# A change to a kernel

A Trainium2 kernel in raw Bass. Each change is traced through the code before it is run; then its result is given, and at the end why.

## The inputs

From the reference program:

~~~python
D_MODEL = 1024
BATCH = 1
SEQ = 256
DEPTH = 2
CHUNK = 64
HG_HEADS = 4
HG_DK = 128
HG_W = HG_HEADS * HG_DK
RET_HEADS = 4
RET_DK = 128
RET_DV = 256
RET_QK = RET_HEADS * RET_DK
RET_V = RET_HEADS * RET_DV
ML_HEADS = 4
ML_DK = 128
ML_DV = 256
ML_QK = ML_HEADS * ML_DK
ML_V = ML_HEADS * ML_DV
CONV_W = 4
D_FF = 4 * D_MODEL
EPS = 1e-6
GATE_CAP = 15.0
ROPE_BASE = 10000.0
N_EVEN = (DEPTH + 1) // 2
N_ODD = DEPTH // 2
EVEN_IN = 4 * HG_W + 2 * RET_QK + 2 * RET_V
EVEN_OUT = HG_W + RET_V
ODD_IN = 2 * ML_QK + 2 * ML_V + 2 * ML_HEADS
DEPTH_2 = 1
N_HEADS_ATTN = 8
HEAD_DIM = 64
ATTN_WIDTH = N_HEADS_ATTN * HEAD_DIM
MOBA_BLOCK = 256
MOBA_TOPK = 3
Q_CHUNK = 32
ROPE_THETA = 500000.0
ROT_DIM = HEAD_DIM // 4
CONV_WIDTH = 512
CONV_K = 3
N_BRANCH = 2
IN_COLS = 3 * ATTN_WIDTH + 3 * CONV_WIDTH + N_BRANCH * D_MODEL
N_GROUPS = 4
EXPERTS_PER_GROUP = 8
N_EXPERTS = N_GROUPS * EXPERTS_PER_GROUP
TOPK_IN_GROUP = 2
D_EXPERT = 512
MOE_BLOCK = 128
N_MOD = 6
def setup_inputs(seed=0):
    out = dict(first_inputs(seed))
    for name, value in second_inputs(seed + 1).items():
        if name != "x":
            out[name + "_2"] = value
    return out
def setup_inputs(seed=0):
    import zlib
    import numpy as np
    out = dict(_drawn_inputs(seed))
    spreads = {}
    factors = {'hg_lower_bound': 2.865,
     'od_conv_b': 6.742,
     'b_ada_2': 5.265,
     'g_norm1_2': 8.0,
     'g_norm2_2': 35.877,
     'g_q_2': 64.0,
     'g_k_2': 64.0,
     'conv_b_2': 64.0,
     'b_rg_2': 64.0,
     'b_re_2': 64.0,
     'w_pa_2': 3.709}
    for name, (base, spread) in spreads.items():
        noise = np.random.default_rng([zlib.crc32(name.encode()), seed]).standard_normal(out[name].shape)
        drawn = base * np.exp(spread * noise) if base else spread * noise
        out[name] = __import__('jax').numpy.asarray(drawn.astype(out[name].dtype))
    for name, factor in factors.items():
        out[name] = (out[name] * factor).astype(out[name].dtype)
    return out
~~~

## The kernel

This version passes the check below. Parts that the changes do not touch are left out, as marked.

~~~python
from contextlib import ExitStack
import numpy as np
import concourse.bass as bass
from concourse import mybir
F32 = mybir.dt.float32
ALU = mybir.AluOpType
ACT = mybir.ActivationFunctionType
AX = mybir.AxisListType
P = 128
T = 256
TT = T // P
D = 1024
KT = D // P
FF = 4096
EPS = 1e-6
NB = 512
CH = 64
HG_D = 128
RV_D = 256
QK = 128
AH, AD = 8, 64
NE, NG, EG, DE = 32, 4, 8, 512
GCAP = 15.0
SLOTS = 3
WSLOTS = 4
BW = 4096
BIG = 1.0e30
EV_IN, EV_OUT = 10, 3
MLP_B = 2 * (FF // NB)
OD_IN, OD_OUT = 6, 2
IN2, PA, PB, WO = 10, 1, 1, 2
B_EV_IN = 0
B_EV_OUT = B_EV_IN + EV_IN
B_MLP0 = B_EV_OUT + EV_OUT
B_OD_IN = B_MLP0 + MLP_B
B_OD_OUT = B_OD_IN + OD_IN
B_MLP1 = B_OD_OUT + OD_OUT
B_IN2 = B_MLP1 + MLP_B
B_PA = B_IN2 + 8
B_PB = B_IN2 + 10
B_IN2_AT = [B_IN2 + b for b in (0, 1, 2, 3, 4, 5, 6, 7, 9, 11)]
B_WO = B_IN2 + IN2 + PA + PB
B_MOE = B_WO + WO
ADA = 6
C_ID = 0
C_TRI = C_ID + P
C_CAU = C_TRI + P
C_NEG = C_CAU + P
C_SEL = C_NEG + 3 * P
C_CS2 = C_SEL + 4 * P
C_FIRST = C_CS2 + 4 * 8
C_ONE = C_FIRST + 8
C_PLACE = C_ONE + P
C_STEP = C_PLACE + 64
C_KEEP = C_STEP + 8
M_LEV = 0
M_DEC = M_LEV + 8 * P
M_CS = M_DEC + 4 * 3 * P
M_END = M_CS + 4 * 64
R_G = 0
R_CW = 32
R_CB = 64
R_G1, R_G2 = 72, 80
R_CW2 = 88
R_CB2 = 100
R_C = 104
R_END = 112
PROJ_BLOCKS = ([B_EV_IN + b for b in range(EV_IN)] + [B_OD_IN + b for b in range(OD_IN)]
               + B_IN2_AT)
SEVEN = ([B_EV_IN + b for b in (1, 2, 3, 8, 9)] + [B_OD_IN + b for b in (1, 2, 3, 5)]
         + B_IN2_AT[1:])
SUM_BUFS = ((0, 2, 3), (3, 0, 2), (2, 3, 0))
MIX_EV = [(6, 0, 1536, 0), (7, 1, 1536, 0), (4, 0, 4096, 4), (5, 0, 4608, 8), (6, 1, 4096, 4), (7, 1, 4608, 8)]
MIX_OD = [(4, 0, 2048, 0), (6, 1, 2048, 0), (5, 0, 2560, 4), (7, 1, 2560, 4)]
Y_BLOCKS = [B_EV_OUT + EV_OUT - 1, B_OD_OUT + OD_OUT - 1]
NGRP = FF // NB
AR_END = 14592
CAP = 32
GRP = 4
QUADS = NE // GRP
QB = 3 * GRP
MOE_BLOCKS = QUADS * QB
MOE_SLOTS = (6, 7, 3, 1, 9, 5, 4, 2, 0, 8)
NSLOT = len(MOE_SLOTS)
def moe_block_slot(j):
    return MOE_SLOTS[j % NSLOT]
def moe_fulls(j):
    return len([i for i in range(j) if moe_block_slot(i) == moe_block_slot(j)])
LAST_SLOTS = tuple(moe_block_slot(j) for j in range(MOE_BLOCKS - GRP, MOE_BLOCKS))
def moe_slot_fills(s):
    return len([i for i in range(MOE_BLOCKS) if moe_block_slot(i) == s])
def ring_fulls(s):
    return len([b for b in range(B_MOE) if b % SLOTS == s]) if s < SLOTS else 0
def shape_constants():
    i = np.arange(P)
    s, t = i[:, None], i[None, :]
    keep = np.zeros((P, C_KEEP), np.float32)
    keep[:, C_ID:C_ID + P] = s == t
    keep[:, C_TRI:C_TRI + P] = (s <= t) & (s // CH == t // CH)
    keep[:, C_CAU:C_CAU + P] = s <= t
    neg = np.where(t > s, -BIG, 0.0)
    keep[:, C_NEG:C_NEG + P] = neg
    keep[:, C_NEG + 2 * P:C_NEG + 3 * P] = neg
    for h in range(4):
        keep[h, C_SEL + h * P:C_SEL + (h + 1) * P] = 1.0
    pos = np.arange(T, dtype=np.float32)
    half = 8
    inv = (500000.0 ** (-np.arange(0, 2 * half, 2, dtype=np.float32) / np.float32(2 * half))).astype(np.float32)
    ang = (pos[:, None] * inv[None, :]).astype(np.float32)
    for tt in range(TT):
        keep[:, C_CS2 + tt * 8:C_CS2 + tt * 8 + 8] = np.cos(ang[tt * P:(tt + 1) * P])
        keep[:, C_CS2 + 16 + tt * 8:C_CS2 + 16 + tt * 8 + 8] = np.sin(ang[tt * P:(tt + 1) * P])
    keep[:, C_FIRST:C_FIRST + 8] = np.arange(8, 0, -1)
    keep[:, C_ONE:C_ONE + P] = 1.0
    keep[:, C_PLACE:C_PLACE + 64] = np.arange(1, 65)
    keep[:, C_STEP:C_STEP + T // CAP] = np.arange(T // CAP) * CAP + 0.5
    mix = np.zeros((P, M_END), np.float32)
    mix[:, M_LEV:M_LEV + P] = s == t
    for n in range(7):
        m = 1 << n
        mix[:, M_LEV + (n + 1) * P:M_LEV + (n + 2) * P] = (
            (s // (2 * m) == t // (2 * m)) & (s // m % 2 == 0) & (t // m % 2 == 1))
    for h in range(4):
        lg = np.log1p(-np.exp2(-5.0 - h))
        at = M_DEC + h * 3 * P
        diag = np.where(s <= t, np.exp(lg * (t - s)), 0.0)
        mix[:, at:at + P] = diag
        mix[:, at + P:at + 2 * P] = np.exp(lg * (t + P - s))
        mix[:, at + 2 * P:at + 3 * P] = diag
    inv = (10000.0 ** (-np.arange(64, dtype=np.float32) / np.float32(64))).astype(np.float32)
    ang = (pos[:, None] * inv[None, :]).astype(np.float32)
    for tt in range(TT):
        mix[:, M_CS + tt * 64:M_CS + tt * 64 + 64] = np.cos(ang[tt * P:(tt + 1) * P])
        mix[:, M_CS + 128 + tt * 64:M_CS + 128 + tt * 64 + 64] = np.sin(ang[tt * P:(tt + 1) * P])
    return keep, mix
def block_program(nc, A, out):
    ctx = ExitStack()
    with ctx:
        sems = {}
        def sem(name):
            if name not in sems:
                sems[name] = ctx.enter_context(nc.semaphore(name))
            return sems[name]
        def sb(name, *shape):
            return ctx.enter_context(nc.sbuf_tensor(name, list(shape), F32))
        def sb_i(name, *shape):
            return ctx.enter_context(nc.sbuf_tensor(name, list(shape), mybir.dt.int32))
        X = sb("x_rows", P, TT, D)
        XH = sb("normalised", P, TT * D + KT * T)
        XN = XH[:, 0:TT * D].rearrange("p (t n) -> p t n", t=TT)
        HT = XH[:, TT * D:TT * D + KT * T].rearrange("p (k t) -> p k t", k=KT)
        PR = sb("proj_rows", P, TT, 10 * NB)
        W = sb("weights", P, WSLOTS, BW)
        AR = sb("arena", P, AR_END)
        GA = sb("ga_rows", P, 2, D)
        CK = sb("constants", P, C_KEEP)
        GC = sb("g_cols", P, R_END)
        BC = sb("b_ada_cols", P, 48)
        MC = sb("mod_cols", P, 4, KT)
        GM = sb("gain_cols", P, 2, KT)
        ST = sb("stats", P, 256)
        HN = sb("head_gains", P, 128 + 256 + 256 + 128)
        RB = sb("router_bias", P, NG + NE)
        WR = sb("router_weights", P, KT, NG + NE)
        WG = sb("gate_weights", P, KT, 8)
        G4 = sb("gate_bias", 4, 4)
        PS = ctx.enter_context(nc.psum_tensor("PS", [P, 8, NB], F32))
        GB = PR[:, 0, 0:D]
        def ar(at, *shape):
            n = int(np.prod(shape))
            v = AR[:, at:at + n]
            if len(shape) == 1:
                return v
            names = "abcd"[:len(shape)]
            return v.rearrange(f"p ({' '.join(names)}) -> p {' '.join(names)}",
                               **{c: k for c, k in zip(names[:-1], shape[:-1])})
        K1 = 1024
        QT, KTT, BT = ar(0, 4, T), ar(K1, 4, T), ar(2 * K1, 4, T)
        EX = [ar((3 + i) * K1, K1) for i in range(2)]
        QS = [ar((5 + i) * K1, 4, T) for i in range(2)]
        KS = [ar((7 + i) * K1, 4, T) for i in range(2)]
        SC = ar(9 * K1, 8, P)
        TMP = ar(10 * K1, K1)
        ROWS = ar(9 * K1, 2 * P)
        S01 = ar(11 * K1, 4, P)
        MX = ar(11 * K1 + 512, M_END)
        LB = ar(3 * K1, 3, 512)
        BO = ar(10 * K1, 512)
        LF = ar(5 * K1, 2, 512)
        RR = XN[:, :, :]
        RT = ar(0, 8, T)
        PT = ar(2 * K1, 4, 3 * P)
        HB = ar(4 * K1, 2 * K1)
        YT = ar(8 * K1, 12, T)
        CR = ar(11 * K1, 8 * (T + 3))
        CRv = CR.rearrange("p (a b) -> p a b", a=8)
        CT = ar(0, 8, T)
        HBW = ar(6 * K1, 4, 3 * P)
        GR = AR[0:4, 4 * K1:6 * K1].rearrange("p (a b) -> p a b", a=8)
        T2 = ar(0, 8, T)
        AS = ar(2 * K1, AH, 3 * P)
        APT = ar(5 * K1, 24, P)
        UT = ar(8 * K1, 4 * (T + 2))
        UTv = UT.rearrange("p (a b) -> p a b", a=4)
        BGT = ar(9 * K1 + 16, 4, T)
        YBT = ar(10 * K1 + 16, 4, T)
        YAT = ar(11 * K1 + 16, 4, T)
        YA = ar(12 * K1 + 16, 2, 512)
        MT = ar(0, 8, T)
        HID = ar(0, 4 * NGRP, T)
        S2 = ar(8 * K1, 2 * NGRP, P)
        S3 = ar(10 * K1, 2 * NGRP, P)
        S4 = ar(12 * K1, 2 * NGRP, P)
        PRF = PR[:, :, :].rearrange("p a b -> p (a b)")
        AC = PRF[:, 2 * K1:5 * K1].rearrange("p (a b) -> p a b", a=ADA)
        AW = PRF[:, 6 * K1:10 * K1].rearrange("p (k n) -> p k n", k=KT)
        def quarter(v):
            return v.rearrange("p (k n) -> p k n", k=2)
        def product_sums(m):
            t3, t2, t4 = [W[:, SLOTS, i * K1:(i + 1) * K1].rearrange("p (k n) -> p k n", k=4)
                          for i in (SUM_BUFS[m % 3][0], 1, SUM_BUFS[m % 3][1])]
            return t2, t3, t4
        def row_sums(b):
            at = (GA[:, :, :].rearrange("p a b -> p (a b)"), PR[:, 1, 3072:5120],
                  XH[:, 0:TT * D])[(b >= B_OD_IN) + (b >= B_IN2)]
            return [at[:, i * 512:(i + 1) * 512].rearrange("p (k t) -> p k t", k=4) for i in range(4)]
        def part_rows(b):
            i = b % 2
            if b >= B_IN2_AT[7]:
                return ar(2 * K1 + (B_IN2_AT.index(b) % 2) * K1, K1)
            if b >= B_IN2:
                return PR[:, i, 4096:5120]
            if b >= B_OD_IN:
                return PR[:, 0, 3072 + i * K1:3072 + (i + 1) * K1]
            if b >= B_EV_IN + 8:
                return ar((3 + 2 * i) * K1, K1)
            return PR[:, i, 4096:5120]
        T2W = [quarter(W[:, SLOTS, i * K1:(i + 1) * K1]) for i in range(2)]
        T3W = [quarter(W[:, SLOTS, (2 + i) * K1:(3 + i) * K1]) for i in range(2)]
        T4W = [quarter(PRF[:, K1:2 * K1]), quarter(PRF[:, 5 * K1:6 * K1])]
        YA1 = HT[:, 0:2, :].rearrange("p k t -> p (k t)")
        YSQ = [HT[:, 4:8, :].rearrange("p k t -> p (k t)"), PRF[:, K1:2 * K1]]
        CWC, SEL, RK = [HN[:, i * TT * NE:(i + 1) * TT * NE].rearrange("p (t e) -> p t e", t=TT) for i in range(3)]
        H2R = ar(0, TT, D)
        LT = PRF[0:NG + NE, 2 * BW + D + 640:2 * BW + D + 640 + T]
        XG = X[:, 0, :].rearrange("p (k t) -> p k t", k=KT)
        SGU, HIDR = X[:, 1, 0:NB], X[:, 1, NB:D]
        HIDT = GA[:, 0, 0:NB].rearrange("p (k t) -> p k t", k=4)
        SWT = GA[:, 0, NB:NB + T]
        SEL1 = GA[:, 0, NB + T:D].rearrange("p (t e c) -> p t e c", t=TT, e=GRP)
        SELW = HN[:, 512:768].rearrange("p (t e c) -> p t e c", t=TT, e=GRP)
        YSB = PRF[:, 2 * BW:2 * BW + D]
        RNDS = sb_i("rounds", P, 1)
        CS = ST[:, 104:112]
        IDN = CK[:, C_ID:C_ID + P]
        ONE = CK[:, C_ONE:C_ONE + P]
        def colb(ap, n):
            return ap.unsqueeze(2).to_broadcast([P, ap.shape[1], n])
        def midb(ap, n):
            return ap.unsqueeze(1).to_broadcast([P, n, ap.shape[1]])
        def moe_slot(j):
            s = moe_block_slot(j)
            if s < WSLOTS:
                return W[:, s, :]
            if s < WSLOTS + 2:
                return PRF[:, (s - WSLOTS) * BW:(s - WSLOTS + 1) * BW]
            if s == WSLOTS + 4:
                return XH[:, 0:BW]
            if s == WSLOTS + 5:
                return AR[:, 2 * K1:2 * K1 + BW]
            at = AR_END - (WSLOTS + 4 - s) * BW
            return AR[:, at:at + BW]
        def rounds(eng):
            eng.wait_ge(sem("rounds"), 1)
            return eng.value_load(RNDS[0:1, 0:1], min_val=1, max_val=T // CAP)
        def slot_of(b):
            return b % SLOTS
        def fulls(b):
            return 16 * (b // SLOTS + 1)
        def n_type(w, at):
            return w[:, bass.ds(at, NB)].rearrange("(k p) n -> p k n", p=P)
        def k_type(w, at):
            return w[bass.ds(at, NB), :].rearrange("(k p) n -> p k n", p=P)
        def wn(s):
            return W[:, s, :].rearrange("p (k n) -> p k n", k=KT)
        def wk(s):
            return W[:, s, :].rearrange("p (k n) -> p k n", k=4)
        ROW_LOADS = [(R_G + 8 * (2 * l + i), 0, A["norm_g"][l, 2 * i].rearrange("(k p) -> k p", p=P))
                     for l in range(2) for i in range(2)]
        ROW_LOADS += [
            (R_CW, 0, A["od_conv_w"][0].rearrange("j (k p) -> (j k) p", p=P)),
            (R_CB, 0, A["od_conv_b"].rearrange("a (k p) -> (a k) p", p=P)),
            (R_G1, 0, A["g_norm1_2"].rearrange("a (k p) -> (a k) p", p=P)),
            (R_G2, 0, A["g_norm2_2"].rearrange("a (k p) -> (a k) p", p=P)),
            (R_CW2, 0, A["conv_w_2"][0].rearrange("j (k p) -> (j k) p", p=P)),
            (R_CB2, 0, A["conv_b_2"].rearrange("a (k p) -> (a k) p", p=P)),
            (R_C, 0, A["c_2"].rearrange("a (k p) -> (a k) p", p=P)),
            (0, P, A["b_ada_2"].rearrange("a (k p) -> (a k) p", p=P)),
        ]
        def row_loads(queue, loads):
            for at, col, src in loads:
                queue.dma_start(ROWS[at:at + src.shape[0], col:col + P], src).then_inc(sem("rows_in"), 16)
        def small_loads(ld):
            ld("head_in", HN[:, 0:128], A["ev_hg_norm_g"][0].partition_broadcast(P))
            ld("head_in", HN[:, 128:384], A["ev_ret_norm_g"][0].partition_broadcast(P))
            ld("head_in", HN[:, 384:640], A["od_ml_norm_g"][0].partition_broadcast(P))
            ld("head_in", HN[:, 640:704], A["g_q_2"][0].partition_broadcast(P))
            ld("head_in", HN[:, 704:768], A["g_k_2"][0].partition_broadcast(P))
            ld("router_in", RB[:, 0:NG], A["b_rg_2"][0].partition_broadcast(P))
            ld("router_in", RB[:, NG:NG + NE], A["b_re_2"][0].partition_broadcast(P))
            ld("router_in", WR[:, :, 0:NG], A["w_rg_2"][0].rearrange("(k p) n -> p k n", p=P))
            ld("router_in", WR[:, :, NG:NG + NE], A["w_re_2"][0].rearrange("(k p) n -> p k n", p=P))
            ld("gate_in", WG[:, :, :], A["od_w_in"][0, :, 6 * NB:6 * NB + 8].rearrange("(k p) n -> p k n", p=P))
            for g in range(2):
                ld("gate_in", G4[:, g:g + 1], A["od_gate_b"][0, g].rearrange("(h a) -> h a", a=1))
        block = ctx.enter_context(nc.Block())
        @block.sync
        def _(sp):
            def load(b, src):
                s = slot_of(b)
                if b >= SLOTS:
                    sp.wait_ge(sem("block_used"), b - SLOTS + 1)
                sp.dma_start(W[:, s, :].rearrange("p (k n) -> p k n", n=src.shape[2]), src)\
                  .then_inc(sem(f"slot{s}_full"), 16)
            xv = A["x"][0].rearrange("(t p) n -> p t n", p=P)
            sp.dma_start(IDN, A["keep"][:, 0:P]).then_inc(sem("const_in"), 16)
            for tt in range(TT):
                sp.dma_start(X[:, tt, :], xv[:, tt, :]).then_inc(sem(f"x{tt}_in"), 16)
            def ld(name, dst, src):
                sp.dma_start(dst, src).then_inc(sem(name), 16)
            w1f = A["w1_2"][0].rearrange("e d f -> (e d) f")
            w3f = A["w3_2"][0].rearrange("e d f -> (e d) f")
            w2f = A["w2_2"][0].rearrange("e d f -> (e d) f")
            def expert_load(j):
                q, kind, x = j // QB, j % QB // GRP, j % GRP
                e = q * GRP + x
                src = (w1f[e * D:(e + 1) * D], w3f[e * D:(e + 1) * D], w2f[e * DE:(e + 1) * DE])[kind]
                sp.dma_start(moe_slot(j), src.rearrange("(p k) n -> p (k n)", p=P))\
                  .then_inc(sem(f"slot{moe_block_slot(j)}_full"), 16)
            for b in range(EV_IN):
                load(B_EV_IN + b, n_type(A["ev_w_in"][0], b * NB))
                if b == 0:
                    ld("lb_in", LB, A["hg_lower_bound"].partition_broadcast(P))
                elif b == 2:
                    row_loads(nc.sync, ROW_LOADS[1:])
                    ld("mix_in", MX, A["mix"])
                    ld("mix_in", CK[:, P:C_KEEP], A["keep"][:, P:C_KEEP])
                elif b == 3:
                    small_loads(ld)
            for b in range(EV_OUT):
                load(B_EV_OUT + b, k_type(A["ev_w_out"][0], b * NB))
            def mlp_loads(l, base):
                w1, w2 = A["mlp_w1"][l], A["mlp_w2"][l]
                for b in range(MLP_B):
                    if b < NGRP:
                        load(base + b, n_type(w1, b * NB))
                    else:
                        load(base + b, k_type(w2, (b - NGRP) * NB))
                    if l == 0 and b == 2:
                        ld("ga_in", GA[:, 0, :], A["b_ada_2"][0, 2 * D:3 * D].partition_broadcast(P))
                        ld("ga_in", GA[:, 1, :], A["b_ada_2"][0, 5 * D:6 * D].partition_broadcast(P))
                    if 3 <= b < 3 + ADA:
                        j = ADA * l + b - 3
                        sp.wait_ge(sem("ada_free"), j + 1)
                        sp.dma_start(AW, n_type(A["w_ada_2"][0], j * NB)).then_inc(sem("ada_full"), 16)
            mlp_loads(0, B_MLP0)
            for b in range(OD_IN):
                load(B_OD_IN + b, n_type(A["od_w_in"][0], b * NB))
            for b in range(OD_OUT):
                load(B_OD_OUT + b, k_type(A["od_w_out"][0], b * NB))
            mlp_loads(1, B_MLP1)
            for b in range(8):
                load(B_IN2_AT[b], n_type(A["w_in_2"][0], b * NB))
            load(B_PA, k_type(A["w_pa_2"][0], 0))
            load(B_IN2_AT[8], n_type(A["w_in_2"][0], 8 * NB))
            load(B_PB, k_type(A["w_pb_2"][0], 0))
            load(B_IN2_AT[9], n_type(A["w_in_2"][0], 9 * NB))
            for b in range(WO):
                load(B_WO + b, k_type(A["w_o_2"][0], b * NB))
            def slot_free(j, before):
                sp.wait_ge(sem("block_used"), before + (B_MOE + (j - NSLOT) // GRP * GRP + GRP))
            def last_load(x, half):
                e, at = NE - GRP + x, slice(half * NB, (half + 1) * NB)
                src = w2f[e * DE:(e + 1) * DE].rearrange("(p k) n -> p k n", p=P)
                dst = moe_slot(MOE_BLOCKS - GRP + x).rearrange("p (k n) -> p k n", k=4)
                sp.dma_start(dst[:, :, at], src[:, :, at]).then_inc(sem(f"last{half}_full"), 16)
            def round_loads(first, before):
                for j in range(first, MOE_BLOCKS - GRP):
                    if j >= NSLOT:
                        slot_free(j, before)
                    expert_load(j)
                for x in range(GRP):
                    slot_free(MOE_BLOCKS - GRP + x, before)
                    last_load(x, 0)
                for x in range(GRP):
                    last_load(x, 1)
            sp.wait_ge(sem("block_used"), B_PB + 1)
            expert_load(0)
            expert_load(1)
            sp.wait_ge(sem("block_used"), B_IN2_AT[9] + 1)
            expert_load(2)
            expert_load(3)
            sp.wait_ge(sem("part_sum"), len(SEVEN))
            expert_load(4)
            sp.wait_ge(sem("merged"), 2)
            expert_load(5)
            sp.wait_ge(sem("mg_T"), 3)
            expert_load(6)
            for c in range(2):
                sp.wait_ge(sem("block_used"), B_WO + c + 1)
                expert_load(7 + c)
            sp.wait_ge(sem("h2_raw"), 4)
            expert_load(9)
            round_loads(NSLOT, 0)
            n_rounds = rounds(sp)
            with sp.If(n_rounds > 1):
                with sp.Fori(1, n_rounds) as r:
                    sp.wait_ge(sem("block_used"), r * MOE_BLOCKS + B_MOE)
                    round_loads(0, r * MOE_BLOCKS)
            out_v = out[0].rearrange("(t p) n -> p t n", p=P)
            for half in range(2):
                at = slice(half * NB, (half + 1) * NB)
                for tt in range(TT):
                    sp.wait_ge(sem(f"x_final{tt}"), half + 1)
                    sp.dma_start(out_v[:, tt, at], X[:, tt, at]).then_inc(sem("out_stored"), 16)
            sp.wait_ge(sem("out_stored"), 64)
        @block.gpsimd
        def _(pool):
            powers = [0]
            def power(a, b, n, name, count):
                powers[0] += 1
                pool.wait_ge(sem(name), count)
                nc.gpsimd.tensor_scalar(ST[:, a:b], ST[:, a:b], 1.0 / n, EPS, ALU.mult, ALU.add)\
                    .then_inc(sem("mean_ready"), 1)
                pool.wait_ge(sem("mean_ready"), powers[0])
                nc.gpsimd.tensor_tensor(ST[:, a:b], ST[:, a:b], ST[:, 192:192 + b - a], ALU.pow)\
                    .then_inc(sem("rstd_ready"), 1)
            def mean_power(at, other, name, count):
                powers[0] += 1
                pool.wait_ge(sem(name), count)
                more = EPS if other is None else ST[:, other:other + 1]
                nc.gpsimd.tensor_scalar(ST[:, at:at + 1], ST[:, at:at + 1], more, 0.0 if other is None else EPS,
                                        ALU.add, ALU.add).then_inc(sem("mean_ready"), 1)
                pool.wait_ge(sem("mean_ready"), powers[0])
                nc.gpsimd.tensor_tensor(ST[:, at:at + 1], ST[:, at:at + 1], ST[:, 192:193], ALU.pow)\
                    .then_inc(sem("rstd_ready"), 1)
            def norm_powers(n):
                mean_power(0, None, "x_sq", 3 * n + 1)
                mean_power(1, 4, "x_sq", 3 * n + 3)
            def y_powers(r):
                mean_power(2, None, "y_sq", 3 * r + 1)
                mean_power(3, 5, "y_sq", 3 * r + 3)
            def gains(r, name, count):
                pool.wait_ge(sem(name), count)
                nc.gpsimd.dma_start(GB, A["norm_g"][r // 2, 1 + 2 * (r % 2)].partition_broadcast(P))\
                    .then_inc(sem("gain_in"), 16)
# ... lines 457 to 473 left out
            def rope_step(out_, in0, in1, op):
                nc.gpsimd.tensor_tensor(out_, in0, in1, op).then_inc(sem("rope_step"), 1)
                steps[0] += 1
                pool.wait_ge(sem("rope_step"), steps[0])
# ... lines 478 to 510 left out
            def quad(bank, srcs):
                for j, s in enumerate(srcs):
                    last = nc.tensor.transpose(PS[:, bank, j * P:(j + 1) * P], s, IDN)
                return last
            def transpose_stream(n, warm=0):
                for q in range(4):
                    tt, half = q // 2, q % 2
                    if q == 2:
                        keep_warm(7, warm)
                    if half == 0:
                        pe.wait_ge(sem("xn_ready"), 2 * n + tt + 1)
                    quad(4 + q, [XN[:, tt, (4 * half + j) * P:(4 * half + j + 1) * P] for j in range(4)])\
                        .then_inc(sem("xT_ready"), 1)
            def keep_warm(bank, n):
                for _ in range(n):
                    mm(PS[:, bank, :], IDN, CK[:, 0:NB], start=True, stop=True)
            def open_rows(tt):
                for half in range(2):
                    mm(PS[:, 2 * tt + half, :], IDN, X[:, tt, half * NB:(half + 1) * NB],
                       start=True, stop=False, skip_group_check=True)
# ... lines 531 to 555 left out
                def product(at, lhs, rhs, first):
                    for k in range(4):
                        last = mm(at, lhs[:, k, :], rhs[:, k, :], start=(first and k == 0), stop=(k == 3),
                                  skip_group_check=not first)
                    return last
# ... lines 561 to 577 left out
            def modulation(l):
                pe.wait_ge(sem("ada_sum"), ADA * (l + 1))
                pe.wait_ge(sem("y_rows"), 3 * l + 1)
                for j in range(4):
                    for n in range(4):
                        mm(PS[:, 7, 4 * j + n:4 * j + n + 1], AC[:, j, n * P:(n + 1) * P], ONE[:, 0:1],
                           start=True, stop=True)
                for j in range(2):
                    last = mm(PS[:, j, :], ONE, AC[:, 4 + j, :], start=True, stop=True)
                last.then_inc(sem("mod_raw"), 1)
# ... lines 588 to 590 left out
                def step(tt, kk, n):
                    return mm(PS[:, bank + 2 * tt + n, :], lhs[:, k0 + kk, tt * P:(tt + 1) * P],
                              wk(s)[:, kk, n * NB:(n + 1) * NB],
                              start=(first and kk == 0), stop=(last_k and kk == 3))
# ... lines 595 to 611 left out
            def idle_products(n, rhs):
                for _ in range(n):
                    mm(PS[:, 3, 0:rhs.shape[1]], IDN, rhs, start=True, stop=True)
# ... lines 615 to 697 left out
            def mixed_T(quads, ready, values_):
                for (bank, tt, col, _), value in zip(quads, values_):
                    pe.wait_ge(sem(ready), value)
                    quad(bank, [PR[:, tt, col + j * P:col + (j + 1) * P] for j in range(4)])\
                        .then_inc(sem("mix_T_raw"), 1)
            def scores(lhs, waits):
                for h in range(4):
                    pe.wait_ge(sem(waits[h][0]), waits[h][1])
                    mm(PS[:, 4 + h, 0:T], lhs[:, 4 + h, 0:P], lhs[:, h, 0:T], start=True, stop=True)
                    mm(PS[:, 4 + h, T:T + P], lhs[:, 4 + h, P:T], lhs[:, h, P:T], start=True, stop=True)\
                        .then_inc(sem("score_raw"), 1)
# ... lines 709 to 751 left out
                def product(bank, g, lhs, k0, rows, rhs):
                    for i in range(2):
                        last = mm(PS[:, bank, :], lhs[:, k0 + i, rows], rhs[:, i, :],
                                  start=(g == 0 and i == 0), stop=(g == NGRP - 1 and i == 1))
                    if g == NGRP - 1 and bank < 6:
                        last.then_inc(sem("y_part"), 1)
                    return last
# ... lines 759 to 834 left out
            def logits(h):
                pr = slice(64 * (h % 2), 64 * (h % 2) + 64)
                bank = 4 + h % 4
                if h >= 4:
                    pe.wait_ge(sem("at_s"), h - 3)
                mm(PS[:, bank, 0:P], T2[pr, h // 2, 0:P], T2[pr, 4 + h // 2, 0:P], start=True, stop=True)
                mm(PS[:, bank, P:3 * P], T2[pr, h // 2, P:T], T2[pr, 4 + h // 2, 0:T], start=True, stop=True)\
                    .then_inc(sem("at_s_raw"), 1)
# ... lines 843 to 924 left out
            def gather():
                for dt in range(KT):
                    for tt in range(TT):
                        last = mm(PS[:, 6 + dt // 4, (dt % 4) * P:(dt % 4 + 1) * P], H2R[:, tt, dt * P:(dt + 1) * P],
                                  SEL1[:, tt, :, :], start=(tt == 0), stop=(tt == TT - 1))
                    if dt % 4 == 3:
                        last.then_inc(sem("ex_gather"), 1)
            def scatter(half, last_quad=False):
                for tt in range(TT):
                    last = mm(PS[:, 2 * tt + half, :], SWT[:, tt * P:(tt + 1) * P], YSB[:, half * NB:(half + 1) * NB],
                              start=False, stop=last_quad, skip_group_check=True)
                    if last_quad:
                        last.then_inc(sem(f"moe_half{half}"), 1)
# ... lines 938 to 940 left out
                def arrived(kind):
                    for x in range(GRP):
                        j = q * QB + kind * GRP + x
                        s = moe_block_slot(j)
                        fills = moe_slot_fills(s) - (0 if s not in LAST_SLOTS else 1)
                        pe.wait_ge(sem(f"slot{s}_full"), r * (16 * fills) + 16 * (ring_fulls(s) + moe_fulls(j) + 1))
# ... lines 947 to 997 left out
            def expert_round(r):
                pe.wait_ge(sem("ex_places"), r * QUADS + 1)
                gather()
                for q in range(QUADS):
                    quad_of_experts(q, r)
                pe.wait_ge(sem("ex_y1"), r * QUADS + QUADS)
                scatter(1, True)
# ... lines 1005 to 1010 left out
        def _(act):
            a = nc.scalar.activation
            chain = [0]
            def link(ins):
                chain[0] += 1
                ins.then_inc(sem("act_step"), 1)
                act.wait_ge(sem("act_step"), chain[0])
            n_proj = [0]
            def evac(cols, func, scale=1.0):
                n = n_proj[0]
                act.wait_ge(sem("block_used"), PROJ_BLOCKS[n] + 1)
                src = PS[:, 2 * (n % 2):2 * (n % 2) + 2, :]
                a(PR[:, :, cols:cols + NB], src, func, scale=scale).then_inc(sem("proj_taken"), 1)
                n_proj[0] += 1
                act.wait_ge(sem("proj_taken"), n + 1)
            def part(b, i):
                m, n = SEVEN.index(b), PROJ_BLOCKS.index(b)
                bank = 2 * (n % 2)
                at = (0, 512, T, 768)[i]
                src = PS[:, bank + 1, T:NB] if i == 1 else PS[:, bank, 0:T]
                act.wait_ge(sem("proj_part"), 5 * m + i + 1)
                a(part_rows(b)[:, at:at + T], src, ACT.Copy).then_inc(sem("part_read"), 1)
            def parts(b):
                for i in range(4):
                    part(b, i)
            def finish(b, cols, func=ACT.Copy, scale=1.0):
                m, n = SEVEN.index(b), PROJ_BLOCKS.index(b)
                act.wait_ge(sem("part_sum"), m + 1)
                act.wait_ge(sem("block_used"), b + 1)
                last = a(PR[:, 1, cols:cols + T], PS[:, 2 * (n % 2), 0:T], func, scale=scale)
                if func != ACT.Copy or scale != 1.0:
                    top, low = PR[:, 0, cols:cols + NB], PR[:, 1, cols + T:cols + NB]
                    a(top, top, func, scale=scale)
                    last = a(low, low, func, scale=scale)
                last.then_inc(sem("proj_taken"), 1)
                n_proj[0] += 1
                act.wait_ge(sem("proj_taken"), n + 1)
            LEFT, RIGHT = slice(0, NB), slice(NB, D)
            PIECES = ((0, slice(0, D), 0), (1, LEFT, 1), (1, RIGHT, 4))
            def stream_squares(n, pieces=PIECES):
                for i, (tt, at, to) in enumerate(pieces):
                    act.wait_ge(sem("x_new"), 3 * (n - 1) + i + 1)
                    a(XN[:, tt, at], X[:, tt, at], ACT.Square, scale=D ** -0.5, accum_out=ST[:, to:to + 1])\
                        .then_inc(sem("x_sq"), 1)
# ... lines 1055 to 1093 left out
            def level_exp(n):
                act.wait_ge(sem("hg_diff"), n)
                a(EX[(n - 1) % 2], EX[(n - 1) % 2], ACT.Exp).then_inc(sem("hg_exp"), 1)
            def even_evac(b):
                evac(b * NB, *kinds[b])
# ... lines 1099 to 1106 left out
            def squares(src, dst, wait, v, name):
                act.wait_ge(sem(wait), v)
                a(dst, src, ACT.Square).then_inc(sem(name), 1)
# ... lines 1110 to 1117 left out
            def shifted_norm(n):
                for tt in range(TT):
                    act.wait_ge(sem("xT_ready"), 4 * n + 2 * tt + 2)
                    for k in range(4, KT):
                        last = a(HT[:, k, tt * P:(tt + 1) * P], PS[:, 5 + 2 * tt, (k - 4) * P:(k - 3) * P],
                                 ACT.Identity, bias=MC[:, 2 * (n - 4), k:k + 1], scale=GM[:, n - 4, k:k + 1])
                    last.then_inc(sem("hT_high"), 1)
            n_mix = [0]
            def mix_evac(quads):
                for bank, tt, _, tile0 in quads:
                    n_mix[0] += 1
                    act.wait_ge(sem("mix_T_raw"), n_mix[0])
                    a(YT[:, tile0:tile0 + 4, tt * P:(tt + 1) * P],
                      PS[:, bank, :].rearrange("p (h t) -> p h t", h=4), ACT.Copy).then_inc(sem("mix_T"), 1)
# ... lines 1132 to 1151 left out
            def next_norm():
                n_norm[0] += 1
                stream_squares(n_norm[0])
# ... lines 1155 to 1168 left out
            def mlp_square(l):
                for i, (tt, at, to) in enumerate(((0, slice(0, D), 2), (1, RIGHT, 5), (1, LEFT, 3))):
                    act.wait_ge(sem("y_rows"), 3 * l + i + 1)
                    a(YSQ[tt][:, at], XN[:, tt, at], ACT.Square, scale=D ** -0.5, accum_out=ST[:, to:to + 1])\
                        .then_inc(sem("y_sq"), 1)
                next_norm()
# ... lines 1175 to 1208 left out
            def head_squares(tt):
                act.wait_ge(sem("ml_o"), tt + 1)
                for h in range(4):
                    at = slice(h * RV_D, (h + 1) * RV_D)
                    last = a(XN[:, tt, at], HB[:, tt * D + h * RV_D:tt * D + (h + 1) * RV_D], ACT.Square,
                             accum_out=ST[:, 16 + 4 * tt + h:17 + 4 * tt + h])
                last.then_inc(sem("mix_sq"), 1)
# ... lines 1216 to 1226 left out
            IN = B_IN2_AT
# ... lines 1228 to 1244 left out
            def logit_exps(h):
                a(AS[:, h, 0:P], AS[:, h, 0:P], ACT.Exp, bias=ST[:, 32 + h:33 + h], scale=AD ** -0.5,
                  accum_out=ST[:, 48 + h:49 + h]).then_inc(sem("at_exp"), 1)
                a(AS[:, h, P:3 * P], AS[:, h, P:3 * P], ACT.Exp, bias=ST[:, 40 + h:41 + h], scale=AD ** -0.5,
                  accum_out=ST[:, 56 + h:57 + h]).then_inc(sem("at_exp"), 1)
# ... lines 1250 to 1307 left out
            def take_gather(n):
                act.wait_ge(sem("ex_gather"), n * 2 + 1)
                a(XG[:, 0:4, :], PS[:, 6, :].rearrange("p (k t) -> p k t", k=4), ACT.Copy).then_inc(sem("ex_xg0"), 1)
            def quad_of_experts(n, last_quad):
                act.wait_ge(sem("block_used"), n * QB + (B_MOE + GRP))
                a(SGU, PS[:, 4, :], ACT.Silu).then_inc(sem("ex_silu"), 1)
                act.wait_ge(sem("ex_T"), n + 1)
                a(HIDT, PS[:, 4, :].rearrange("p (k t) -> p k t", k=4), ACT.Copy).then_inc(sem("ex_hT"), 1)
                if not last_quad:
                    take_gather(n + 1)
# ... lines 1318 to 1332 left out
        def _(dve):
            v = nc.vector
            chain = [0]
            def link(ins):
                chain[0] += 1
                ins.then_inc(sem("dve_step"), 1)
                dve.wait_ge(sem("dve_step"), chain[0])
            def tell(ins, name, value):
                ins.then_inc(sem(name), 1)
                dve.wait_ge(sem(name), value)
            rstd_n = [0]
            def rstd():
                rstd_n[0] += 1
                dve.wait_ge(sem("rstd_ready"), rstd_n[0])
# ... lines 1347 to 1371 left out
            def residual(r):
                LEFT, RIGHT = slice(0, NB), slice(NB, D)
                def scaled(tt, at, count):
                    dve.wait_ge(sem("y_sq"), 3 * r + count)
                    y = XN[:, tt, at] if r % 2 else PS[:, 2 * tt:2 * tt + 2, :].rearrange("p a b -> p (a b)")[:, at]
                    link(v.tensor_tensor(XN[:, tt, at], y, GB[:, at], ALU.mult))
                def added(tt, at, count):
                    tell(v.scalar_tensor_tensor(X[:, tt, at], XN[:, tt, at], ST[:, 2 + tt:3 + tt], X[:, tt, at],
                                                ALU.mult, ALU.add), "x_new", 3 * r + count)
# ... lines 1381 to 1391 left out
            def row_halves(b):
                a11, a12, a21, a22 = HT[:, 0:4, 0:P], HT[:, 4:8, 0:P], HT[:, 0:4, P:T], HT[:, 4:8, P:T]
                s1, s2, s3, s4 = row_sums(b)
                if b < B_IN2:
                    dve.wait_ge(sem("hT_ready"), 4 * norm_n[0])
                else:
                    dve.wait_ge(sem("hT_ready"), 16 + TT)
                    dve.wait_ge(sem("hT_high"), TT)
                link(v.tensor_tensor(s1, a21, a22, ALU.add))
                link(v.tensor_tensor(s2, s1, a11, ALU.subtract))
                link(v.tensor_tensor(s3, a11, a21, ALU.subtract))
                v.tensor_tensor(s4, a12, s2, ALU.subtract).then_inc(sem("row_sums"), 1)
# ... lines 1404 to 1416 left out
            def last_sum(b):
                m = SEVEN.index(b)
                t2, _, t4 = product_sums(m)
                if m:
                    dve.wait_ge(sem("proj_part"), 5 * m - 1)
                v.tensor_tensor(t4, wn(slot_of(b))[:, 4:8, 0:T], t2, ALU.subtract).then_inc(sem("col_sums"), 1)
            def part_sums(b, cols):
                m, n = SEVEN.index(b), PROJ_BLOCKS.index(b)
                c = part_rows(b)
                dve.wait_ge(sem("part_read"), 4 * m + 4)
                dve.wait_ge(sem("proj_part"), 5 * m + 5)
                link(v.tensor_tensor(PR[:, 0, cols:cols + NB], c[:, 0:NB], PS[:, 2 * (n % 2) + 1, :], ALU.add))
                tell(v.tensor_tensor(PR[:, 1, cols + T:cols + NB], c[:, NB:NB + T], c[:, NB + T:2 * NB], ALU.add),
                     "part_sum", m + 1)
            def modulation(l):
                dve.wait_ge(sem("mod_raw"), l + 1)
                link(v.tensor_tensor(MC[:, 2 * l:2 * l + 2, :].rearrange("p a b -> p (a b)"), PS[:, 7, 0:16],
                                     BC[:, 24 * l:24 * l + 16], ALU.add))
                if l == 0:
                    dve.wait_ge(sem("ga_in"), 32)
                ga = GA[:, l, :].rearrange("p (a b) -> p a b", a=2)
                link(v.tensor_tensor(ga, ga, PS[:, 0:2, :], ALU.add))
            def head_norm(src, sq, groups, width, g, gate, tmp, name, value, gate_at=None):
                v.tensor_reduce(ST[:, 16:16 + groups], sq, AX.X, ALU.add).then_inc(sem("sums_ready"), 1)
                rstd()
                link(v.tensor_tensor(tmp, src, colb(ST[:, 16:16 + groups], width), ALU.mult))
                link(v.tensor_tensor(tmp, tmp, midb(g, groups), ALU.mult))
                half = groups // 2
                if gate_at is not None:
                    dve.wait_ge(sem("proj_taken"), gate_at)
                for tt in range(TT):
                    tell(v.tensor_tensor(gate[tt], gate[tt], tmp[:, tt * half:(tt + 1) * half, :], ALU.mult),
                         name + "_half", 2 * (value - 1) + tt + 1)
                dve.sem_inc(sem(name), 1)
# ... lines 1451 to 1469 left out
            F = PR[:, :, NB:2 * NB]
# ... lines 1471 to 1502 left out
                    def end(c):
                        return bv[:, :, c, CH - 1:CH].to_broadcast([P, 4, CH])
# ... lines 1505 to 1509 left out
            def masked(n):
                dve.wait_ge(sem("hg_prod"), n + 1)
                bank = 4 + 2 * (n % 2)
                src = PS[:, bank:bank + 2, :].rearrange("p b (h t) -> p (b h) t", h=4)
                mask = midb(MX[:, M_LEV + n * P:M_LEV + (n + 1) * P], 8)
                if n == 0:
                    tell(v.tensor_tensor(SC, src, mask, ALU.mult), "hg_masked", 1)
                else:
                    t = TMP.rearrange("p (g t) -> p g t", g=8)
                    link(v.tensor_tensor(t, src, mask, ALU.mult))
                    tell(v.tensor_tensor(SC, SC, t, ALU.add), "hg_masked", n + 1)
# ... lines 1521 to 1559 left out
            def hidden_sums(l, g):
                dve.wait_ge(sem("hid_ready"), NGRP * l + g + 1)
                a11, a12 = HID[:, 4 * g:4 * g + 2, 0:P], HID[:, 4 * g + 2:4 * g + 4, 0:P]
                a21, a22 = HID[:, 4 * g:4 * g + 2, P:T], HID[:, 4 * g + 2:4 * g + 4, P:T]
                at = slice(2 * g, 2 * g + 2)
                link(v.tensor_tensor(S3[:, at, :], a11, a21, ALU.subtract))
                link(v.tensor_tensor(a21, a21, a22, ALU.add))
                link(v.tensor_tensor(S2[:, at, :], a21, a11, ALU.subtract))
                v.tensor_tensor(S4[:, at, :], a12, S2[:, at, :], ALU.subtract).then_inc(sem("hid_sums"), 1)
            def weight_sums(l, base, g):
                b, e = base + NGRP + g, g % 2
                s = slot_of(b)
                if g >= 2:
                    dve.wait_ge(sem("block_used"), b - 1)
                dve.wait_ge(sem(f"slot{s}_full"), fulls(b))
                w = wk(s)
                b11, b12, b21, b22 = w[:, 0:2, 0:NB], w[:, 0:2, NB:D], w[:, 2:4, 0:NB], w[:, 2:4, NB:D]
                link(v.tensor_tensor(T3W[e], b22, b12, ALU.subtract))
                link(v.tensor_tensor(b12, b12, b11, ALU.subtract))
                link(v.tensor_tensor(T2W[e], b22, b12, ALU.subtract))
                v.tensor_tensor(T4W[e], b21, T2W[e], ALU.subtract).then_inc(sem("w_sums"), 1)
            def ada_sums(j):
                dve.wait_ge(sem("ada_full"), 16 * (j + 1))
                acc = AC[:, j % ADA, :]
                link(v.tensor_scalar(acc, AW[:, 0, :], CS[:, 0:1], None, ALU.mult))
                for k in range(1, KT):
                    step = v.scalar_tensor_tensor(acc, AW[:, k, :], CS[:, k:k + 1], acc, ALU.mult, ALU.add)
                    if k < KT - 1:
                        link(step)
                    else:
                        tell(step, "ada_sum", j + 1)
                dve.sem_inc(sem("ada_free"), 1)
# ... lines 1592 to 1607 left out
            def mlp(l, base):
                if l == 0:
                    dve.wait_ge(sem("c_silu"), 1)
                for g in range(NGRP):
                    if g == NGRP - 1:
                        weight_sums(l, base, 0)
                    hidden_sums(l, g)
                    if g < ADA:
                        ada_sums(ADA * l + g)
                for g in range(1, NGRP):
                    weight_sums(l, base, g)
                mlp_rows(l, base)
# ... lines 1620 to 1644 left out
                def tap(j, c=c):
                    return GC[:, R_CW + 8 * j + c:R_CW + 8 * j + c + 1]
# ... lines 1647 to 1707 left out
            IN = B_IN2_AT
# ... lines 1709 to 1777 left out
                def tap2(j, c=c):
                    return GC[:, R_CW2 + 4 * j + c:R_CW2 + 4 * j + c + 1]
# ... lines 1780 to 1804 left out
            def gated_residual(pieces):
                for i, (tt, at, name, count) in enumerate(pieces):
                    dve.wait_ge(sem(name), count)
                    y = PS[:, 2 * tt:2 * tt + 2, :].rearrange("p a b -> p (a b)")[:, at]
                    link(v.tensor_tensor(XN[:, tt, at], y, GA[:, 0, at], ALU.mult))
                    tell(v.tensor_tensor(X[:, tt, at], X[:, tt, at], XN[:, tt, at], ALU.add), "x_new", 13 + i)
# ... lines 1811 to 1818 left out
            L = scratch[:, 0:TT * (NG + NE)].rearrange("p (t n) -> p t n", t=TT)
# ... lines 1820 to 1824 left out
            def st(at, a, b, c=1):
                at += 128
                flat = scratch[:, at:at + a * b * c]
                if c == 1:
                    return flat.rearrange("p (a b) -> p a b", a=a)
                return flat.rearrange("p (a b c) -> p a b c", a=a, b=b)
            def first_max(x, width, mx, hot):
                link(v.tensor_reduce(mx, x, AX.X, ALU.max))
                link(v.tensor_tensor(hot, x, colb(mx, width), ALU.is_equal))
                link(v.tensor_tensor(hot, hot, midb(CK[:, C_FIRST:C_FIRST + width], TT), ALU.mult))
                link(v.tensor_reduce(ST[:, 140:142], hot, AX.X, ALU.max))
                link(v.tensor_tensor(hot, hot, colb(ST[:, 140:142], width), ALU.is_equal))
# ... lines 1837 to 1856 left out
            PLACE = CK[:, C_PLACE:C_PLACE + CAP].unsqueeze(1).unsqueeze(1).to_broadcast([P, TT, GRP, CAP])
            def of_quad(table, i):
                return table[:, :, bass.ds(i * GRP, GRP)].unsqueeze(3).to_broadcast([P, TT, GRP, CAP])
            def places(i):
                v.tensor_tensor(SEL1, PLACE, of_quad(RK, i), ALU.is_equal).then_inc(sem("ex_places"), 1)
# ... lines 1862 to 1881 left out
            def weights(n, i):
                dve.wait_ge(sem("ex_places"), n + 1)
                v.tensor_tensor(SELW, SEL1, of_quad(CWC, i), ALU.mult).then_inc(sem("ex_weights"), 1)
            def take_gather(n):
                dve.wait_ge(sem("ex_gather"), n * 2 + 2)
                v.tensor_copy(XG[:, 4:8, :], PS[:, 7, :].rearrange("p (k t) -> p k t", k=4))\
                    .then_inc(sem("ex_xg1"), 1)
# ... lines 1889 to 1905 left out
            def next_round(r):
                v.tensor_scalar(RK, RK, -float(CAP), None, ALU.add).then_inc(sem("next_places"), 1)
                dve.wait_ge(sem("next_places"), r + 1)
                places(0)
# ... lines 1910 to 1927 left out
_IN = ["x", "norm_g", "hg_lower_bound", "ev_w_in", "ev_hg_norm_g", "ev_ret_norm_g", "ev_w_out", "od_w_in",
# ... lines 1929 to 1931 left out
def kernel(**inputs):
# ... lines 1933 to 1940 left out
    for name, a in arrays.items():
        A[name[3:]] = nc.dram_tensor(name, a.shape, F32, kind="ExternalInput").ap()
    out = nc.dram_tensor("out", (1, T, D), F32, kind="ExternalOutput").ap()
# ... lines 1944 to 1947 left out
~~~

## The check

Each version is built for the chip and then run in the instruction-level simulator with its race detector on. The run must end, and the outputs must be finite and agree with the reference within bounds. A version can fail by a data race, a semaphore race, a deadlock, NaN or inf, wrong values, a read of memory that it has not written, or a refusal by the build. The simulator fills memory that was never written with NaN and refuses most reads of bytes that still belong to an earlier tile.

## Change 1, to the kernel above

~~~diff
--- before.py
+++ after.py
@@ -251,6 +251,7 @@
         SELW = HN[:, 512:768].rearrange("p (t e c) -> p t e c", t=TT, e=GRP)
         YSB = PRF[:, 2 * BW:2 * BW + D]
         RNDS = sb_i("rounds", P, 1)
+        ZZ = sb("zz", P, 1100)
         CS = ST[:, 104:112]
         IDN = CK[:, C_ID:C_ID + P]
         ONE = CK[:, C_ONE:C_ONE + P]
~~~

### Trace

1. The diff has one hunk. It adds `ZZ = sb("zz", P, 1100)` directly after `RNDS = sb_i("rounds", P, 1)`. It touches SBUF allocation only: shape [128, 1100], dtype F32 through `sb`. No semaphore, PSUM bank, index or instruction is altered.

2. Is the new name read or written anywhere? No printed line uses `ZZ`, and the hunk adds no instruction. It needs no writer and brings no unwritten read. It shadows no printed name, since `zz` and `ZZ` occur nowhere else in the printed code.

3. How long does the buffer live? `sb` is `ctx.enter_context(nc.sbuf_tensor(name, list(shape), F32))`, and `ctx` is the ExitStack around the whole program. Nothing printed closes it early. Therefore every `sb` tensor is live at once and each adds to the same per-partition total. `ar(...)`, `quarter(...)`, `PRF`, `XG` and the like are views and add nothing.

4. Cost of the new tensor: 1100 elements at 4 bytes are 4400 bytes per partition.

5. Is there room? The constants come first. C_TRI = 128, C_CAU = 256, C_NEG = 384, C_SEL = 768, C_CS2 = 1280, C_FIRST = 1312, C_ONE = 1320, C_PLACE = 1448, C_STEP = 1512, C_KEEP = 1520. R_END = 112 and AR_END = 14592.

6. Fp32 words per partition, with a running total:
   - X, 2·1024 = 2048: 2048.
   - XH, 2048 + 8·256 = 4096: 6144.
   - PR, 2·5120 = 10240: 16384.
   - W, 4·4096 = 16384: 32768.
   - AR, 14592: 47360.
   - GA, 2048: 49408.
   - CK, 1520: 50928.
   - GC, 112: 51040.
   - BC, 48: 51088.
   - MC, 4·8 = 32: 51120.
   - GM, 2·8 = 16: 51136.
   - ST, 256: 51392.
   - HN, 128 + 256 + 256 + 128 = 768: 52160.
   - RB, 36: 52196.
   - WR, 8·36 = 288: 52484.
   - WG, 8·8 = 64: 52548.
   - G4, 4 words (four partitions, but the bytes are reserved on all 128): 52552.
   - RNDS, one int32: 52553.

7. In bytes, the version before the change holds 52553 · 4 = 210212. PS is PSUM and does not count here.

8. The limit: the Trainium skill (SBUF) gives 224 KiB active per partition, less 16 KiB for the DMA-descriptor scratch, so about 208 KiB usable. That is 229376 − 16384 = 212992 bytes. The old version leaves 212992 − 210212 = 2780 bytes, which agrees with it building.

9. With the change the total is 210212 + 4400 = 214612 bytes. This exceeds 212992 by 1620 bytes. Padding between tensors, or an allocation in a left-out line, could only raise the total.

10. Could the carveout be absent, so that the full 229376 bytes serve? Then 14764 bytes would be left and the tensor would fit. The kernel issues DMAs from the GpSimd queue, for example `nc.gpsimd.dma_start(GB, ...)`, whose descriptors live in rings in that SBUF scratch. The reservation is therefore in use here, and the page states the figure as usable space after it. The word "about" leaves a little doubt, but 1620 bytes is more than rounding: 16 KiB and 224 KiB are exact in the size table.

11. Could an unused tensor be dropped before it takes space? `nc.sbuf_tensor` is entered as a context and takes its addresses at that point, before any instruction is traced. The raw program does its own allocation, and nothing printed removes unused tensors.

12. Could the tensor reuse freed space? Every earlier tensor is still open in `ctx`, as step 3 shows, so there is none.

13. Bodies of several helpers (`norm`, `mlp_rows`, `kernel` and others) are partly left out. They are unchanged, and nothing in them can lower the sum of the printed `sb` lines.

14. Weighing: no order, semaphore or value changes, so races, deadlock and wrong results have no source in the diff. The only fault is space: 214612 bytes asked of 212992, met at allocation on every schedule and before any instruction runs. The forecast is a refusal by the build for lack of SBUF.

Verdict before the run: the build refuses it (chance of passing: 5 in 100).

### Result

The version was refused by the build.

~~~text
AssertionError: ran out of SBUF while allocating tensor zz (dt.float32[128, 1100]); need 4400B, have 2588B (base=226756, top=229344)
  line 1945, in kernel: block_program(nc, A, out)
  line 254, in block_program: ZZ = sb("zz", P, 1100)
  line 145, in sb: return ctx.enter_context(nc.sbuf_tensor(name, list(shape), F32))
~~~

## Why change 1 failed

Another version passed the same check. Against the failing version:

~~~diff
--- before.py
+++ after.py
@@ -251,7 +251,7 @@
         SELW = HN[:, 512:768].rearrange("p (t e c) -> p t e c", t=TT, e=GRP)
         YSB = PRF[:, 2 * BW:2 * BW + D]
         RNDS = sb_i("rounds", P, 1)
-        ZZ = sb("zz", P, 1100)
+        ZZ = sb("zz", P, 200)
         CS = ST[:, 104:112]
         IDN = CK[:, C_ID:C_ID + P]
         ONE = CK[:, C_ONE:C_ONE + P]
~~~

The added line `ZZ = sb("zz", P, 1100)` asks for 1100 · 4 = 4400 bytes per partition. `sb` enters `nc.sbuf_tensor` into `ctx`, the ExitStack held open around the whole program, so every earlier tensor is still allocated when `zz` comes. Views made by `ar(...)` and `PRF` add nothing.

The message gives the arithmetic: the free range runs from base=226756 to top=229344, which is 2588 bytes. The request is 1812 bytes too large, and the assertion falls inside `sb`, called from the `ZZ` line.

The printed tensors before it sum to 210212 bytes. With the 16 KiB DMA scratch of the Trainium skill (SBUF) that makes 226596, so 160 bytes of the base are not accounted for by the printed shapes. They are likely padding or another small allocation. The top lies 32 bytes below 224 KiB = 229376.

The deciding rule is that concurrently live SBUF tensors must fit the usable bytes of a partition. The size comes from the skill page, the exact remainder from the message.

The passing version writes `ZZ = sb("zz", P, 200)`, which needs 800 bytes and fits in 2588. No printed line uses `ZZ`, so the smaller size cures the overflow by reducing the demand.

On a chip. The build refuses this version, so no program exists and nothing reaches a chip.

The trace in hindsight. The forecast was right. Steps 8 and 9 decided it, on the sum made in steps 6 and 7, and they reached the real cause.

Step 8 is false in "The old version leaves 212992 − 210212 = 2780 bytes": the message shows 2588, because the base is 160 bytes higher and the top 32 bytes lower than the sum assumed. Step 9 is false in "This exceeds 212992 by 1620 bytes": the shortfall is 4400 − 2588 = 1812 bytes. Step 14 repeats the same inexact figures in "214612 bytes asked of 212992". Step 9 did allow for padding or an unprinted allocation.

The result settles the doubts of steps 10 to 12: base=226756 agrees with a reserved 16 KiB scratch, and the unused tensor was neither dropped nor placed in freed space. The sum in step 6 recounts correctly.

To carry over. When a change adds an SBUF tensor to a program whose tensors all stay open in one ExitStack, add up every live tensor in bytes per partition and compare with 224 KiB less the 16 KiB DMA scratch, even if nothing uses the new tensor. Leave a margin of a few hundred bytes, since here the space left was 192 bytes below the printed sum's figure.
